# A change to a kernel

A Trainium2 kernel in Tile. Each change is traced through the code before it is run; then its result is given, and at the end why.

## The inputs

From the reference program:

~~~python
D_MODEL = 1024
BATCH = 1
SEQ = 256
DEPTH = 2
GRID_W = 64
CTX_LEN = 256
EPS = 1e-6
CHUNK = 64
F32 = jnp.float32
NA_HEAD_DIM = 64
NA_WIDTH = D_MODEL // 2
NA_HEADS = NA_WIDTH // NA_HEAD_DIM
WIN_ROWS = 8
WIN_COLS = 16
COL_BLOCK = 16
HG_WIDTH = D_MODEL // 2
HG_HEAD_DIM = 128
HG_HEADS = HG_WIDTH // HG_HEAD_DIM
EVEN_IN = 3 * NA_WIDTH + 5 * HG_WIDTH
EVEN_MIX = NA_WIDTH + HG_WIDTH
SSD_INNER = 2 * D_MODEL
SSD_HEAD_DIM = 64
SSD_HEADS = SSD_INNER // SSD_HEAD_DIM
SSD_GROUPS = 4
SSD_STATE = 128
SSD_CONV = 3
SSD_XBC = SSD_INNER + 2 * SSD_GROUPS * SSD_STATE
SSD_IN = SSD_INNER + SSD_XBC + 2 * SSD_HEADS
D_FF = ((8 * D_MODEL // 3 + 127) // 128) * 128
FFN_CONV = 3
N_EVEN = (DEPTH + 1) // 2
N_ODD = DEPTH // 2
kernel_name = 'hybrid_natten_hgrn2_ssd_prefix_dit'
~~~

The reference program's inputs, by name, type and shape:

~~~text
x: float32 [1, 256, 1024]
c: float32 [1, 1024]
ctx: float32 [1, 256, 1024]
c_ctx: float32 [1024]
w_mod: float32 [2, 1024, 6144]
b_mod: float32 [2, 6144]
norm_mix: float32 [2, 1024]
norm_ffn: float32 [2, 1024]
ffn_w_up: float32 [2, 1024, 5632]
ffn_conv_w: float32 [2, 3, 2816]
ffn_conv_b: float32 [2, 2816]
ffn_w_down: float32 [2, 2816, 1024]
hy_w_in: float32 [1, 1024, 4096]
hy_w_out: float32 [1, 1024, 1024]
na_q_gain: float32 [1, 64]
na_k_gain: float32 [1, 64]
na_rpb: float32 [1, 8, 15, 31]
hg_out_gain: float32 [1, 128]
hg_lb_fwd: float32 [3, 512]
hg_lb_bwd: float32 [3, 512]
ssd_w_in: float32 [1, 1024, 5184]
ssd_conv_w: float32 [1, 3, 3072]
ssd_conv_b: float32 [1, 3072]
ssd_dt_bias_fwd: float32 [1, 32]
ssd_dt_bias_bwd: float32 [1, 32]
ssd_a_log_fwd: float32 [1, 32]
ssd_a_log_bwd: float32 [1, 32]
ssd_d: float32 [1, 32]
ssd_norm_gain: float32 [1, 2048]
ssd_w_out: float32 [1, 2048, 1024]
~~~

## The kernel

This version passes the check below. Parts that the changes do not touch are left out, as marked.

~~~python
from contextlib import ExitStack
import numpy as np
import concourse.bass as bass
import concourse.tile as tile
from concourse import mybir
F32 = mybir.dt.float32
F32R = mybir.dt.float32r
I32 = mybir.dt.int32
U8 = mybir.dt.uint8
AF = mybir.ActivationFunctionType
ALU = mybir.AluOpType
AX = mybir.AxisListType
P = 128
T = 512
S = 256
NK = 8
D_FF = 2816
NFF = D_FF // P
FF_CHUNKS = ((0, 8), (8, 7), (15, 7))
EPS = 1e-6
NEG = -1e30
STREAMS = (0, 1)
def cust(ap, off, dims):
    return bass.AP(tensor=ap.tensor, offset=ap.offset + off,
                   ap=[list(ap.ap[0])] + [list(d) for d in dims])
def mod_cols(g, kt):
    if g == 0:
        return kt, 8 + kt
    if g == 2:
        return 24 + kt, 32 + kt
    i = (16 if kt < 4 else 40) + 2 * (kt % 4)
    return i, i + 1
class Net:
    def __init__(self, tc, ctx, ins, out):
        self.tc, self.nc, self.ctx, self.i, self.out = tc, tc.nc, ctx, ins, out
        nc = self.nc
        pool = lambda name, bufs, **kw: ctx.enter_context(tc.tile_pool(name=name, bufs=bufs, **kw))
        self.const = pool("const", 1)
        self.main = pool("main", 1)
        self.w = pool("w", 1)
        self.psA = pool("psA", 3, space=bass.MemoryType.PSUM)
        self.psS = pool("psS", 2, space=bass.MemoryType.PSUM)
        self.psB = pool("psB", 3, space=bass.MemoryType.PSUM)
        self.n = 0
        c = self.const
        def load(name, shape, dt=F32, eng=None):
            t = c.tile(shape, dt, name=f"c_{name}")
            (eng or nc.scalar).dma_start(t, ins[name])
            return t
        self.cc = load("cc", [P, NK, 2], eng=nc.sync)
        self.ident = load("ident", [P, P])
        self.gains = load("gains", [P, 4, NK])
        self.bmod = load("bmod", [P, 2, 48])
        self.h = self.main.tile([P, NK, T], F32, name="h")
        self.ones = c.tile([P, P], F32, name="ones")
        nc.vector.memset(self.ones, 1.0)
        self.eps = c.tile([P, 1], F32, name="eps")
        nc.vector.memset(self.eps, EPS)
        self.modT = c.tile([P, 2, 48, 2], F32, name="modT")
        self.A = c.tile([P, 2, 2, NK, 2], F32, name="A")
        self.pending = []
        s = c.tile([P, NK, 32], F32, name="silu_c")
        nc.vector.memset(s, 0.0)
        nc.scalar.activation(s[:, :, 0:2], self.cc, AF.Silu)
        self.silu_c = s
        self.load = load
    def load_params(self):
        self.small = self.load("small", [P, 32])
        self.fconv = self.load("fconv", [P, 2, NFF, 4])
        self.sconv = self.load("sconv", [P, 24, 4])
    def act_set(self, n, after):
        with self.tc.issue_after(after.ins):
            self.nc.scalar.add_instruction(mybir.InstLoadActFuncSet(
                name=self.nc.get_next_instruction_name(), act_func_set_id=n, engine=mybir.EngineType.Activation,
                ins=[], outs=[]))
    def nm(self, s):
        self.n += 1
        return f"{s}_{self.n}"
    def ps_a(self):
        return self.psA.tile([P, T], F32, tag="a", name=self.nm("a"))
    def ps_s(self):
        return self.psS.tile([P, T], F32, tag="s", name=self.nm("s"))
    def ps_b(self):
        return self.psB.tile([P, T], F32, tag="b", name=self.nm("b"))
    def wsplit(self, src, shape):
        nc = self.nc
        n = shape[1] * shape[2]
        raw = self.w.tile([P, 1024], F32, tag="raw", bufs=5, name=self.nm("raw"))[:, :n]
        nc.sync.dma_start(raw.rearrange("p (a b) -> p a b", a=shape[1]), src)
        hi = self.w.tile([P, 1024], F32R, tag="whi", bufs=4, name=self.nm("whi"))[:, :n]
        lo = self.w.tile([P, 1024], F32R, tag="wlo", bufs=4, name=self.nm("wlo"))[:, :n]
        nc.scalar.copy(hi, raw)
        nc.vector.tensor_tensor(out=lo, in0=raw, in1=hi.bitcast(F32), op=ALU.subtract)
        v = lambda t: t.rearrange("p (a b) -> p a b", a=shape[1])
        return v(hi), v(lo)
    def mm3(self, ps, whi, wlo, xhi, xlo, first, last):
        mm = self.nc.tensor.matmul
        mm(ps, whi, xlo, start=first, stop=False)
        mm(ps, whi, xhi, start=False, stop=False)
        mm(ps, wlo, xhi, start=False, stop=last)
    def proj(self, ps, src, xhi, xlo, k0=0, nk=NK, first=True, last=True, toks=slice(0, T)):
        whi, wlo = self.wsplit(src, [P, nk, P])
        for k in range(nk):
            self.mm3(ps, whi[:, k, :], wlo[:, k, :], xhi[:, k0 + k, toks], xlo[:, k0 + k, toks],
                     first and k == 0, last and k == nk - 1)
    def proj_tm(self, pss, srcs, xhi, xlo, tiles, width):
        kb = 1024 // width
        for b, src in enumerate(srcs):
            whi, wlo = self.wsplit(src, [P, kb, width])
            for kk in range(kb):
                k = b * kb + kk
                for ps, tt in zip(pss, tiles):
                    tok = slice(tt * P, (tt + 1) * P)
                    mm = self.nc.tensor.matmul
                    mm(ps, xhi[:, k, tok], wlo[:, kk, :], start=(k == 0), stop=False)
                    mm(ps, xhi[:, k, tok], whi[:, kk, :], start=False, stop=False)
                    mm(ps, xlo[:, k, tok], whi[:, kk, :], start=False, stop=(k == NK - 1))
    def mod_block(self, l, g, kt, pool=None, bufs=2):
        nc = self.nc
        ps = self.ps_b()
        w = (pool or self.w).tile([P, NK, 2 * P], F32, tag="wm", bufs=bufs, name=self.nm("wm"))
        nc.sync.dma_start(w, self.i["wmod"][l, g, kt])
        for k in range(NK):
            j = k % 4
            nc.tensor.matmul(ps[32 * j:32 * j + 32, :2 * P], self.silu_c[:, k, :], w[:, k, :], start=(k < 4), stop=(k >= 4))
        rows = self.w.tile([P, 2 * P], F32, tag="mrow", bufs=1, name=self.nm("mrow"))
        nc.vector.tensor_copy(rows, ps[:, :2 * P])
        for c in range(2):
            nc.tensor.transpose(ps[:, (2 + c) * P:(3 + c) * P], rows[:, c * P:(c + 1) * P], self.ident)
        i0, i1 = mod_cols(g, kt)
        res = self.w.tile([P, 2, 2], F32, tag="mres", bufs=2, name=self.nm("mres"))
        nc.vector.tensor_reduce(out=res, in_=cust(ps, 2 * P, [[P, 2], [1, 2], [32, 4]]), axis=AX.X, op=ALU.add)
        dst = cust(self.modT[:, l, i0, :], 0, [[(i1 - i0) * 2, 2], [1, 2]])
        bias = cust(self.bmod[:, l, i0:i0 + 1], 0, [[i1 - i0, 2], [0, 2]])
        nc.vector.tensor_tensor(out=dst, in0=res, in1=bias, op=ALU.add)
        if g != 1:
            which = 0 if g == 0 else 1
            nc.vector.tensor_scalar(out=self.A[:, l, which, kt, :], in0=self.modT[:, l, i1, :], scalar1=1.0,
                                    scalar2=self.gains[:, 2 * which + l, kt:kt + 1], op0=ALU.add, op1=ALU.mult)
    def bg(self, n=1):
        for _ in range(n):
            if self.pending:
                self.mod_block(*self.pending.pop(0))
    def mod(self, l, chunk, k, s):
        return self.modT[:, l, chunk * 8 + k, s:s + 1]
    def rsqrt(self, out, ps, n):
        self.nc.scalar.activation(out, ps, AF.Ln, bias=self.eps, scale=1.0 / n)
        self.nc.scalar.activation(out, out, AF.Exp, scale=-0.5)
    def rsqrt_few(self, y, x, n, pool):
        nc = self.nc
        c = y.shape[-1]
        v, t = (pool.tile([P, 4], F32, tag=g, bufs=1, name=self.nm(g))[:, :c] for g in ("rsv", "rst"))
        nc.vector.tensor_scalar(out=v, in0=x, scalar1=1.0 / n, scalar2=EPS, op0=ALU.mult, op1=ALU.add)
        yi = y.bitcast(I32)
        nc.vector.tensor_scalar(out=yi, in0=v.bitcast(I32), scalar1=1, scalar2=None, op0=ALU.logical_shift_right)
        nc.vector.tensor_scalar(out=yi, in0=yi, scalar1=-1.0, scalar2=float(0x5F3759DF), op0=ALU.mult, op1=ALU.add)
        for _ in range(3):
            nc.vector.tensor_tensor(out=t, in0=y, in1=y, op=ALU.mult)
            nc.vector.scalar_tensor_tensor(out=t, in0=t, scalar=-0.5, in1=v, op0=ALU.mult, op1=ALU.mult)
            nc.vector.scalar_tensor_tensor(out=y, in0=t, scalar=1.5, in1=y, op0=ALU.add, op1=ALU.mult)
    def sumsq(self, k, tok):
        nc = self.nc
        n = tok.stop - tok.start
        if k == 0:
            self.acc = self.w.tile([P, T], F32, tag="nacc", bufs=1, name=self.nm("nacc"))[:, :n]
            nc.scalar.activation(self.acc, self.h[:, k, tok], AF.Square)
        else:
            sq = self.w.tile([P, T], F32, tag="nsq", bufs=1, name=self.nm("nsq"))[:, :n]
            nc.scalar.activation(sq, self.h[:, k, tok], AF.Square)
            nc.vector.tensor_tensor(out=self.acc, in0=self.acc, in1=sq, op=ALU.add)
    def norm_r(self, n):
        nc = self.nc
        nt = n // P
        ps = self.ps_b()
        for b in range(nt):
            nc.tensor.matmul(ps[:, b:b + 1], self.acc[:, b * P:(b + 1) * P], self.ones[:, 0:1], start=True, stop=True)
        r = self.w.tile([P, 4], F32, tag="nr", bufs=1, name=self.nm("nr"))[:, :nt]
        self.rsqrt_few(r, ps[:, :nt], 1024, self.w)
        pr = self.ps_b()[:, :n]
        for b in range(nt):
            nc.tensor.matmul(pr[:, b * P:(b + 1) * P], r[:, b:b + 1].to_broadcast([P, P]), self.ident, start=True, stop=True)
        return pr
    def norm_u(self, l, which, k, r, xhi, xlo, streams, pool):
        nc = self.nc
        lo_t = streams[0] * S
        ch_sh = (0, 3)[which]
        t = pool.tile([P, T], F32, tag="nt", bufs=2, name=self.nm("nt"))
        for s in streams:
            tok, rel = slice(s * S, (s + 1) * S), slice(s * S - lo_t, s * S - lo_t + S)
            a, sh = self.A[:, l, which, k, s:s + 1], self.mod(l, ch_sh, k, s)
            nc.vector.scalar_tensor_tensor(out=t[:, rel], in0=self.h[:, k, tok], scalar=a, in1=r[:, rel],
                                           op0=ALU.mult, op1=ALU.mult)
            nc.scalar.activation(xhi[:, k, tok], t[:, rel], AF.Identity, bias=sh)
            nc.vector.scalar_tensor_tensor(out=xlo[:, k, tok], in0=t[:, rel], scalar=sh, in1=xhi[:, k, tok].bitcast(F32),
                                           op0=ALU.add, op1=ALU.subtract)
    def norm_mod(self, l, which, xhi, xlo, streams, pool):
        r = self.norm_r(S * len(streams))
        for k in range(NK):
            self.norm_u(l, which, k, r, xhi, xlo, streams, pool)
    def residual(self, l, chunk, n, ps, streams, final=False):
        for s in streams:
            off = s * S if len(streams) == 2 else 0
            self.nc.vector.scalar_tensor_tensor(
                out=self.h[:, n, s * S:(s + 1) * S], in0=ps[:, off:off + S], scalar=self.mod(l, chunk, n, s),
                in1=self.h[:, n, s * S:(s + 1) * S], op0=ALU.mult, op1=ALU.add)
        if final:
            self.sumsq(n, slice(streams[0] * S, (streams[-1] + 1) * S))
    def split_to(self, hi, lo, src):
        self.nc.scalar.copy(hi, src)
        self.nc.vector.tensor_tensor(out=lo, in0=src, in1=hi.bitcast(F32), op=ALU.subtract)
    def conv3(self, out, ps, cw, nseq):
        nc = self.nc
        nc.scalar.activation(out, ps, AF.Identity, bias=cw[:, 3:4], scale=cw[:, 1:2])
        o = out.rearrange("p (s t) -> p s t", s=nseq)
        a = ps.rearrange("p (s t) -> p s t", s=nseq)
        nc.vector.scalar_tensor_tensor(out=o[:, :, 1:], in0=a[:, :, :S - 1], scalar=cw[:, 0:1], in1=o[:, :, 1:],
                                       op0=ALU.mult, op1=ALU.add)
        nc.vector.scalar_tensor_tensor(out=o[:, :, :S - 1], in0=a[:, :, 1:], scalar=cw[:, 2:3],
                                       in1=o[:, :, :S - 1], op0=ALU.mult, op1=ALU.add)
    def ffn(self, l, streams, xhi, xlo, last):
        nc, tc = self.nc, self.tc
        n = S * len(streams)
        toks = slice(streams[0] * S, (streams[-1] + 1) * S)
        with tc.tile_pool(name=f"ffn{l}", bufs=1) as p:
            self.norm_mod(l, 1, xhi, xlo, streams, p)
            self.bg(4)
            for c, (f0, nf) in enumerate(FF_CHUNKS):
                hh = p.tile([P, NK, n], F32R, tag="hh", name=self.nm("hh"))
                hl = p.tile([P, NK, n], F32R, tag="hl", name=self.nm("hl"))
                for j in range(nf):
# ... lines 231 to 233 left out
                    self.proj(pv, self.i["wup"][l, NFF + f], xhi, xlo, toks=toks)
                    if not last and f % 2 == 1 and f < 8:
                        self.bg()
                    t = p.tile([P, n], F32, tag="t", bufs=2, name=self.nm("t"))
# ... lines 238 to 241 left out
                for m in range(NK):
                    ps = self.ps_a()[:, :n]
                    self.proj(ps, self.i["wdn"][l, m, :, f0:f0 + nf], hh, hl, nk=nf, toks=slice(0, n))
                    self.residual(l, 5, m, ps, streams, not last and c == len(FF_CHUNKS) - 1)
                    if last and c == len(FF_CHUNKS) - 1:
                        nc.scalar.dma_start(self.out[:, m, :], self.h[:, m, S:T])
    def hgrn_consts(self, p):
        nc = self.nc
        x = p.tile([P, 2, 3, 4], F32, name="lbx")
        nc.scalar.dma_start(x, self.i["hg_lb"])
        m = p.tile([P, 2, 4], F32, name="lbm")
        nc.vector.tensor_tensor(out=m, in0=x[:, :, 0], in1=x[:, :, 1], op=ALU.max)
        nc.vector.tensor_tensor(out=m, in0=m, in1=x[:, :, 2], op=ALU.max)
        nc.vector.tensor_tensor(out=x, in0=x, in1=m.unsqueeze(2).to_broadcast([P, 2, 3, 4]), op=ALU.subtract)
        nc.scalar.activation(x, x, AF.Exp)
        o = p.tile([P, 2, 4], F32, name="lbo")
        lb = p.tile([P, 2, 4], F32, name="lb")
        nc.vector.tensor_tensor(out=o, in0=x[:, :, 1], in1=x[:, :, 2], op=ALU.add)
        nc.vector.tensor_tensor(out=m, in0=o, in1=x[:, :, 0], op=ALU.add)
        nc.vector.reciprocal(m, m)
        nc.vector.tensor_tensor(out=lb, in0=x[:, :, 0], in1=m, op=ALU.mult)
        nc.vector.tensor_tensor(out=o, in0=o, in1=m, op=ALU.mult)
        return lb, o
    def hgrn_pair(self, pr, xhi, xlo, p, lb, om, first=None):
        nc = self.nc
# ... lines 267 to 269 left out
        Q = p.tile([P, 2, 2, T], F32, tag="Q", bufs=2, name=self.nm("Q"))
        K = p.tile([P, 2, 2, T], F32, tag="K", bufs=2, name=self.nm("K"))
        f = p.tile([P, 2, 2, T], F32, tag="f", bufs=1, name=self.nm("f"))
        v = p.tile([P, 4, 2, P], F32, tag="v", bufs=2, name=self.nm("v"))
        for kind in range(4):
            for hh in range(2):
                hd = 2 * pr + hh
                if first and 2 * kind + hh < len(first):
                    ps = first[2 * kind + hh]
                else:
                    ps = self.ps_a()
                    self.proj(ps, win[(12, 28, 16, 20)[kind] + hd], xhi, xlo)
                    self.bg()
                if kind == 0:
                    nc.scalar.activation(q[:, hh], ps, AF.Silu)
                elif kind == 1:
                    nc.scalar.activation(gate[:, hh], ps, AF.Silu)
                else:
                    d = kind - 2
                    ff, kk = f[:, 1 - d, hh], K[:, d, hh]
                    nc.scalar.activation(ff, ps, AF.Sigmoid)
                    nc.scalar.activation(kk, ps, AF.Sigmoid, scale=-1.0)
                    nc.vector.tensor_scalar(out=ff, in0=ff, scalar1=om[:, d, hd:hd + 1], scalar2=lb[:, d, hd:hd + 1],
                                            op0=ALU.mult, op1=ALU.add)
                    nc.vector.tensor_scalar(out=kk, in0=kk, scalar1=om[:, d, hd:hd + 1], scalar2=None, op0=ALU.mult)
        pv = [(self.ps_a() if b < 3 else self.ps_s())[:, 0:256] for b in range(4)]
        self.proj_tm(pv, [self.i["wi0"][pr, b] for b in range(2)], xhi, xlo, range(4), 256)
        self.bg(2)
        for tt in range(4):
            nc.scalar.copy(v[:, tt].rearrange("p a b -> p (a b)"), pv[tt])
        att = p.tile([P, 2, 2, 2, S], F32, tag="att", bufs=1, name=self.nm("att"))
        attc = p.tile([P, 8, 32], F32, tag="attc", bufs=1, name=self.nm("attc"))
        blocks = lambda j, nj, t0, nt: cust(att[j:j + nj], t0, [[2 * S, 4], [S + P, 2], [1, nt]])
        flat = lambda t, a: t[:, a].rearrange("p h t -> p (h t)")
        mm = nc.tensor.matmul
        units = [(hh, b) for hh in range(2) for b in range(4)]
        half = lambda t, a, m, h: cust(t[:, a], h * m, [[2 * m, W2 // (2 * m)], [1, m]])
        tot = lambda a, m, h: cust(f[:, a], h * m, [[2 * m, W2 // (2 * m)], [0, m]])
        one = lambda a, m, h: cust(f[:, a], h * m, [[2 * m, W2 // (2 * m)]])
# ... lines 309 to 311 left out
        for m in (0, 1, 2, 4, 8, 16, 32, 64):
            lev = m.bit_length()
            if m < 32:
                kc = p.tile([P, 2, T], F32, tag="kc", bufs=2, name=self.nm("kc"))
# ... lines 316 to 337 left out
            elif m == 32:
# ... lines 339 to 346 left out
                for j in range(4):
                    nc.scalar.copy(blocks(32 * j, 32, 32 * (j ^ 1), 32),
                                   ps[32 * j:32 * j + 32, :256].rearrange("p (a b t) -> p a b t", a=4, b=2))
            else:
                ps = self.ps_b()
                for u, (hh, b) in enumerate(units):
                    for d in (0, 1):
# ... lines 354 to 365 left out
        for hh in range(2):
            ps = self.ps_b()
            for st in STREAMS:
                b0, b1 = slice(st * S, st * S + P), slice(st * S + P, st * S + S)
                o = st * S
                nc.tensor.matmul(ps[:, o:o + P], K[:, 0, hh, b0], Q[:, 1, hh, b1], start=True, stop=True)
                nc.tensor.matmul(ps[:, o + P:o + S], K[:, 1, hh, b1], Q[:, 0, hh, b0], start=True, stop=True)
            nc.scalar.copy(cust(att[:, hh], P, [[2 * S, 2], [1, S]]), ps.rearrange("p (a t) -> p a t", a=2))
        for hh in range(2):
            tf = lambda a, b: f[:, a, hh, b * P:b * P + 1]
            scl = lambda t, s: nc.vector.tensor_scalar(out=t, in0=t, scalar1=s, scalar2=None, op0=ALU.mult)
            scl(Q[:, 1, hh, 3 * P:4 * P], tf(1, 2))
            scl(Q[:, 0, hh, 2 * P:3 * P], tf(0, 3))
            scl(K[:, 0, hh, 0:P], tf(1, 1))
            scl(K[:, 1, hh, P:2 * P], tf(0, 0))
        kT = p.tile([P, 2, 2, 2, P], F32, tag="kT", bufs=1, name=self.nm("kT"))
        Sx = p.tile([P, 2, 2, P], F32, tag="Sx", bufs=1, name=self.nm("Sx"))
        psS = self.ps_b()
        for d in (0, 1):
            ps = self.ps_b()
            for hh in range(2):
                for b in range(2):
                    nc.tensor.transpose(ps[:, (2 * hh + b) * P:(2 * hh + b + 1) * P], K[:, d, hh, b * P:(b + 1) * P],
                                        self.ident)
            nc.scalar.copy(kT[:, d].rearrange("p a b c -> p (a b c)"), ps)
            for hh in range(2):
                for b in range(2):
                    o = (2 * d + hh) * P
                    nc.tensor.matmul(psS[:, o:o + P], kT[:, d, hh, b], v[:, b, hh], start=(b == 0), stop=(b == 1))
        nc.scalar.copy(Sx.rearrange("p a b c -> p (a b c)"), psS)
        for hh in range(2):
            ps = self.ps_b()
            for st in STREAMS:
                o = ps[:, st * S:(st + 1) * S]
                for b in range(2):
                    nc.tensor.matmul(o, v[:, 2 * st + b, hh], att[:, hh, st, b], start=(b == 0),
                                     stop=(b == 1 and st == 0))
                if st == 1:
                    for d in (0, 1):
                        nc.tensor.matmul(o, Sx[:, d, hh], Q[:, 1 - d, hh, S:T], start=False, stop=(d == 1))
            y = self.h[:, 4 + 2 * pr + hh]
            sq = p.tile([P, T], F32, tag="sq", bufs=2, name=self.nm("sq"))
            last = nc.scalar.activation(sq, ps, AF.Square)
            if hh == 0:
                self.act_set(6, last)
            nc.vector.scalar_tensor_tensor(out=y, in0=ps, scalar=self.small[:, 2:3], in1=gate[:, hh],
                                           op0=ALU.mult, op1=ALU.mult)
            pn = self.ps_b()
            nc.tensor.matmul(pn, self.ones, sq, start=True, stop=True)
            self.rsqrt(sq, pn, P)
            nc.vector.tensor_tensor(out=y, in0=y, in1=sq, op=ALU.mult)
    def attention(self, xhi, xlo, mhi, mlo, p):
        nc = self.nc
        win = self.i["win0"]
        qn = p.tile([P, 4, T], F32, name="qn")
        kn = p.tile([P, 4, T], F32, name="kn")
        va = p.tile([P, 4, T], F32, name="va")
        pv = [self.ps_a() if b < 3 else self.ps_s() for b in range(4)]
        self.proj_tm(pv, [self.i["wv0"][b] for b in range(4)], xhi, xlo, range(4), 512)
        self.bg(3)
        for tt in range(4):
            last = nc.scalar.copy(va[:, tt], pv[tt])
        self.act_set(6, last)
        for i in range(4):
            for dst, base, col in ((qn, 0, 0), (kn, 4, 1)):
# ... lines 431 to 433 left out
                sq = p.tile([P, T], F32, tag="sq", bufs=2, name=self.nm("sq"))
                nc.scalar.activation(sq, ps, AF.Square)
                pn = self.ps_b()
                nc.tensor.matmul(pn, self.blk2, sq, start=True, stop=True)
                self.rsqrt(sq, pn, 64)
                nc.vector.scalar_tensor_tensor(out=dst[:, i], in0=ps, scalar=self.qkg[:, col:col + 1], in1=sq,
                                               op0=ALU.mult, op1=ALU.mult)
            for st in (0, 1):
                nkey = 2 if st == 0 else 4
                w = nkey * P
                pTs = []
                for e in range(2):
                    hd, rows = 2 * i + e, slice(64 * e, 64 * e + 64)
                    pT = p.tile([P, 4, S], F32, tag="pT", bufs=3, name=self.nm("pT"))
                    pTs.append(pT)
                    for qt in range(2):
                        ps = self.ps_s()[:, :w]
                        nc.tensor.matmul(ps, qn[rows, i, st * S + qt * P:st * S + (qt + 1) * P], kn[rows, i, :w],
                                         start=True, stop=True)
                        if st == 1:
                            bias = p.tile([P, S], F32, tag="bias", bufs=3, name=self.nm("bias"))
                            nc.sync.dma_start(bias, self.i["bias"][hd, qt])
                            nc.vector.tensor_tensor(out=ps[:, S:], in0=ps[:, S:], in1=bias, op=ALU.add)
                        sm = p.tile([P, 4], F32, tag="sm", bufs=4, name=self.nm("sm"))
                        nc.vector.tensor_reduce(out=sm[:, 0:1], in_=ps, axis=AX.X, op=ALU.max, negate=True)
                        pr = p.tile([P, T], F32, tag="pr", bufs=3, name=self.nm("pr"))[:, :w]
                        nc.scalar.activation(pr, ps, AF.Exp, bias=sm[:, 0:1], accum_out=sm[:, 1:2])
                        nc.vector.reciprocal(sm[:, 2:3], sm[:, 1:2])
                        nc.vector.tensor_scalar(out=pr, in0=pr, scalar1=sm[:, 2:3], scalar2=None, op0=ALU.mult)
                        pt = self.ps_b()[:, :w]
                        for b in range(nkey):
                            nc.tensor.transpose(pt[:, b * P:(b + 1) * P], pr[:, b * P:(b + 1) * P], self.ident)
                        nc.scalar.copy(pT[:, :nkey, qt * P:(qt + 1) * P], pt.rearrange("p (b t) -> p b t", b=nkey))
                po = self.ps_b()
                for b in range(nkey):
                    for e in range(2):
                        hd = 2 * i + e
                        nc.tensor.matmul(po[64 * e:64 * e + 64, :S], va[:, b, hd * 64:(hd + 1) * 64], pTs[e][:, b, :],
                                         start=(b == 0), stop=(b == nkey - 1))
                self.split_to(mhi[:, i, st * S:(st + 1) * S], mlo[:, i, st * S:(st + 1) * S], po[:, :S])
    def hybrid(self, xhi, xlo):
        nc, tc = self.nc, self.tc
        with ExitStack() as es:
            p0 = es.enter_context(tc.tile_pool(name="hy0", bufs=1))
            first = [self.ps_a() if n < 3 else self.ps_s() for n in range(5)]
            with tc.tile_pool(name="nm0", bufs=1) as p:
                for k in range(NK):
                    nc.sync.dma_start(self.h[:, k], self.i["xT"][:, k])
                    self.sumsq(k, slice(0, T))
                r = self.norm_r(T)
                self.mod_block(0, 0, 0, p, 3)
                for k in range(NK):
                    whi, wlo = self.wsplit(self.i["win5"][k], [P, 5, P])
                    if k + 1 < NK:
                        self.mod_block(0, 0, k + 1, p, 3)
                    self.norm_u(0, 0, k, r, xhi, xlo, STREAMS, p)
                    for n in range(5):
                        self.mm3(first[n], whi[:, n], wlo[:, n], xhi[:, k], xlo[:, k], k == 0, k == NK - 1)
            self.load_params()
            self.pending = [(0, 1, k) for k in range(NK)] + [(0, 2, k) for k in range(NK)]
            self.masks = p0.tile([P, 5, 32], U8, name="masks")
            self.id32 = p0.tile([P, 32], F32, name="id32")
            nc.scalar.dma_start(self.id32, self.i["id32"])
            self.blk2 = p0.tile([P, P], F32, name="blk2")
            nc.scalar.dma_start(self.blk2, self.i["blk2"])
            with tc.tile_pool(name="mkw", bufs=1) as p:
                mf = p.tile([P, 5, 32], F32, name="mf")
                nc.scalar.dma_start(mf, self.i["masks"])
                nc.vector.tensor_copy(self.masks, mf)
            lb, om = self.hgrn_consts(p0)
            self.qkg = p0.tile([P, 2], F32, name="qkg")
            nc.vector.tensor_scalar(out=self.qkg[:, 0:1], in0=self.small[:, 0:1], scalar1=0.125, scalar2=None,
                                    op0=ALU.mult)
            nc.vector.tensor_copy(self.qkg[:, 1:2], self.small[:, 1:2])
            with tc.tile_pool(name="hg", bufs=1) as p:
                for pr in range(2):
                    self.hgrn_pair(pr, xhi, xlo, p, lb, om, first if pr == 0 else None)
            p = es.enter_context(tc.tile_pool(name="na", bufs=1))
            mhi = p.tile([P, 4, T], F32R, name="mhi")
            mlo = p.tile([P, 4, T], F32R, name="mlo")
            self.attention(xhi, xlo, mhi, mlo, p)
            for i in range(4, NK):
                self.split_to(xhi[:, i], xlo[:, i], self.h[:, i])
            nc.sync.dma_start(self.h, self.i["xT"])
            self.bg(16)
            self.pending = [(1, g, k) for g in (0, 2, 1) for k in range(NK)]
            for n in range(NK):
                ps = self.ps_a()
                whi, wlo = self.wsplit(self.i["wo0"][n], [P, NK, P])
                for c, k in enumerate((4, 5, 6, 7, 0, 1, 2, 3)):
                    hi, lo = (xhi, xlo) if k >= 4 else (mhi, mlo)
                    self.mm3(ps, whi[:, k], wlo[:, k], hi[:, k], lo[:, k], c == 0, c == 7)
                self.residual(0, 2, n, ps, STREAMS, True)
    def ssd(self, xhi, xlo):
        nc, tc = self.nc, self.tc
        with ExitStack() as es:
            with tc.tile_pool(name="nm1", bufs=1) as pn:
                self.norm_mod(1, 0, xhi, xlo, STREAMS, pn)
            self.bg(4)
            p = es.enter_context(tc.tile_pool(name="dec", bufs=1))
            dec = self.ssd_decays(xhi, xlo, p)
            self.bg(4)
            p = es.enter_context(tc.tile_pool(name="ssd", bufs=1))
            yhi = p.tile([P, 16, S], F32R, name="yhi")
            ylo = p.tile([P, 16, S], F32R, name="ylo")
            for g in range(4):
                self.ssd_group(g, xhi, xlo, p, dec, yhi, ylo)
                self.bg(1)
            for n in range(NK):
                ps = self.ps_a()[:, :S]
                for b in range(2):
                    self.proj(ps, self.i["wo1"][n, b], yhi, ylo, k0=8 * b, first=(b == 0), last=(b == 1),
                              toks=slice(0, S))
                self.residual(1, 2, n, ps, (1,), True)
    def ssd_decays(self, xhi, xlo, p):
        nc, tc = self.nc, self.tc
        d = {}
        keep = lambda name, shape: p.tile(shape, F32, name=name)
        d["cbc"] = nc.dram_tensor("cum_scratch", [2, 2, 32, P], F32, kind="Internal").ap()
# ... lines 553 to 560 left out
        d["maskL"] = p.tile([P, P], U8, name="maskL")
        with tc.tile_pool(name="decw", bufs=1) as q:
            tri = q.tile([P, 6, P], F32, name="tri")
            nc.scalar.dma_start(tri, self.i["tri"])
            nc.vector.tensor_copy(d["maskL"], tri[:, 4, :].bitcast(F32))
            MID_F, MID_B, LE, GE, GT, LT = range(6)
            ps = self.ps_a()
            self.proj(ps, self.i["wdt"], xhi, xlo)
            bias, alog = self.small[:, 3:4], self.small[:, 4:5]
            tl = lambda n: q.tile([P, T], F32, name=n)
            ab, e, l, t, rl = tl("ab"), tl("e"), tl("l"), tl("t"), tl("rl")
            nc.scalar.activation(ab, ps, AF.Abs, bias=bias)
            nc.scalar.activation(rl, ps, AF.Relu, bias=bias)
            nc.scalar.activation(e, ab, AF.Exp, scale=-1.0)
            nc.scalar.activation(l, e, AF.Ln, bias=1.0)
            ts = nc.vector.tensor_scalar
            tt = nc.vector.tensor_tensor
            ts(out=t, in0=e, scalar1=-0.25, scalar2=1.0 / 3, op0=ALU.mult, op1=ALU.add)
            tt(out=t, in0=t, in1=e, op=ALU.mult)
            nc.vector.scalar_tensor_tensor(out=t, in0=t, scalar=-0.5, in1=e, op0=ALU.add, op1=ALU.mult)
            nc.vector.scalar_tensor_tensor(out=t, in0=t, scalar=1.0, in1=e, op0=ALU.add, op1=ALU.mult)
            mk = q.tile([P, T], U8, name="mk")
            ts(out=mk, in0=e, scalar1=1.0 / 64, scalar2=None, op0=ALU.is_lt)
            nc.vector.copy_predicated(l, mk, t)
            tt(out=l, in0=l, in1=rl, op=ALU.add)
            av = q.tile([P, 1], F32, name="av")
            nc.vector.memset(av, 1.0)
            nc.scalar.activation(av[64:P], alog[64:P], AF.Exp)
            ts(out=av[64:P], in0=av[64:P], scalar1=-1.0, scalar2=None, op0=ALU.mult)
            ts(out=l, in0=l, scalar1=av, scalar2=None, op0=ALU.mult)
            pt = self.ps_b()
            for b in range(4):
                nc.tensor.transpose(pt[:, b * P:(b + 1) * P], l[:, b * P:(b + 1) * P], self.ident)
            tok = q.tile([P, 4, 4, 32], F32, name="tokdt")
            nc.vector.tensor_copy(tok.rearrange("p a b c -> p (a b c)"), pt)
            dt = lambda b, dr: tok[:, b, dr, :]
            la = lambda b, dr: tok[:, b, 2 + dr, :]
            mm = nc.tensor.matmul
            pc = self.ps_b()
            for dr in (0, 1):
                for b in (0, 1):
                    o = (dr * 2 + b) * P
                    mm(pc[0:32, o:o + P], la(2 + b, dr), tri[:, (MID_F, MID_B)[dr], :], start=True, stop=True)
            cT = q.tile([32, 4, P], F32, name="cT")
            nc.vector.tensor_copy(cT.rearrange("p a b -> p (a b)"), pc[0:32, :])
            nc.sync.dma_start(d["cbc"].rearrange("d b h t -> h (d b) t"), cT)
            pk = self.ps_b()
            for x in range(4):
                nc.tensor.transpose(pk[:, x * 32:(x + 1) * 32], cT[:, x, :], self.ident[0:32, 0:32])
            ld = q.tile([P, 2, 2, 32], F32, name="ld")
            for dr in (0, 1):
                ts(out=ld[:, dr], in0=tok[:, 2:4, dr, :], scalar1=1e-37, scalar2=None, op0=ALU.max)
            nc.scalar.activation(ld, ld, AF.Ln)
            tt(out=d["alpha"], in0=ld, in1=pk[:, 0:128].rearrange("p (a b c) -> p a b c", a=2, b=2), op=ALU.subtract)
            pe = self.ps_b()
            for dr in (0, 1):
                for b in (0, 1):
                    o = (dr * 2 + b) * 32
                    mm(pe[:, o:o + 32], tri[:, (LE, GE)[dr], :], la(2 + b, dr), start=True, stop=True)
            nc.scalar.activation(d["expc"].rearrange("p a b c -> p (a b c)"), pe[:, 0:128], AF.Exp)
            pw = self.ps_b()
            mm(pw[:, 0:32], tri[:, GT, :], la(2, 0), start=True, stop=True)
            mm(pw[:, 32:64], tri[:, LT, :], la(3, 1), start=True, stop=True)
# ... lines 624 to 628 left out
            tt(out=d["wl"][:, 1], in0=d["wl"][:, 1], in1=dt(3, 1), op=ALU.mult)
            px = self.ps_b()
            mm(px[:, 0:32], tri[:, GT, :], la(0, 0), start=True, stop=False)
            mm(px[:, 0:32], self.ones, la(1, 0), start=False, stop=True)
# ... lines 633 to 637 left out
            for dr in (0, 1):
                tt(out=d["wc"][:, dr], in0=d["wc"][:, dr], in1=tok[:, 0:2, dr, :], op=ALU.mult)
            nc.vector.tensor_copy(d["dtB"], tok[:, 2:4, 1, :])
        return d
    def ssd_group(self, g, xhi, xlo, p, d, yhi, ylo):
        nc = self.nc
        win = self.i["win1"]
        mm = nc.tensor.matmul
        tt = nc.vector.tensor_tensor
        tl = lambda shape, tag, bufs=1: p.tile(shape, F32, tag=tag, bufs=bufs, name=self.nm(tag))
        hs = slice(g * 8, g * 8 + 8)
        xt = tl([P, 4, 4, P], "xt")
        Bt = tl([P, 4, P], "Bt")
        BT = tl([P, T], "BT")
        CT = tl([P, S], "CT")
        for i in range(6):
            idx = (16 + g, 20 + g, *(4 * g + c for c in range(4)))[i]
            n, toks = (S, slice(S, T)) if i == 1 else (T, slice(0, T))
            ps = self.ps_a()[:, :n]
            self.proj(ps, win[idx], xhi, xlo, toks=toks)
# ... lines 658 to 740 left out
    def run(self):
        xhi = self.main.tile([P, NK, T], F32R, name="xhi")
        xlo = self.main.tile([P, NK, T], F32R, name="xlo")
        self.hybrid(xhi, xlo)
        self.ffn(0, STREAMS, xhi, xlo, False)
        self.ssd(xhi, xlo)
        self.ffn(1, (1,), xhi, xlo, True)
# ... lines 748 to 751 left out
    masks = np.stack([((s32 // (2 * m) == t32 // (2 * m)) & (s32 // m != t32 // m)) for m in (1, 2, 4, 8, 16)], 1)
# ... lines 753 to 762 left out
def _bias_index():
    q = np.arange(S)
    r, c = q // 64, q % 64
    dr = r[None, :] - r[:, None] + 7
    dc = c[None, :] - c[:, None] + 15
    start = np.clip(c - 8, 0, 48)[:, None]
    inside = (c[None, :] >= start) & (c[None, :] < start + 16)
    return np.where(inside, dr * 31 + np.clip(dc, 0, 30), 15 * 31)
# ... lines 771 to 812 left out
def kernel(**inputs):
# ... lines 814 to 818 left out
    ins = {k: nc.dram_tensor(f"in_{k}", v.shape, mybir.dt.from_np(v.dtype), kind="ExternalInput").ap()
           for k, v in arrays.items()}
    out = nc.dram_tensor("out_h", (P, NK, S), F32, kind="ExternalOutput").ap()
# ... lines 822 to 827 left out
~~~

## The check

Each version is built for the chip and then run in the instruction-level simulator with its race detector on. The run must end, and the outputs must be finite and agree with the reference within bounds. A version can fail by a data race, a semaphore race, a deadlock, NaN or inf, wrong values, a read of memory that it has not written, or a refusal by the build. The simulator fills memory that was never written with NaN and refuses most reads of bytes that still belong to an earlier tile. Tile gives a tile its slot at its first write; tiles of one tag take their slots in the order in which the code first writes them, while other ready work may be reordered; a deadlock over slots is found when the kernel is built. The race detector takes semaphore waits and drains, with what follows from them, as order. Queue order serves between TensorE's matmuls and transposes, except in the row-tile case below; on another engine it does not order a compute instruction's write after an earlier compute instruction's read, whatever the distance. It also counts as data races, when nothing orders them, two engines on one PSUM bank and 32-partition quadrant, reads included; two matmuls from different row tiles of one tiling mode into one bank and quadrant; and two Pool instructions in which different Q7 cores both read or both write the same 16 partitions, the cores being counted from each operand's start partition. A wait on an engine's compute instruction covers its earlier compute instructions. Most reads of SBUF or PSUM bytes last written under another tensor's name are refused, padding included.

## Change 1, to the kernel above

~~~diff
--- before.py
+++ after.py
@@ -20,6 +20,7 @@
 EPS = 1e-6
 NEG = -1e30
 STREAMS = (0, 1)
+BATCH = 4
 def cust(ap, off, dims):
     return bass.AP(tensor=ap.tensor, offset=ap.offset + off,
                    ap=[list(ap.ap[0])] + [list(d) for d in dims])
@@ -59,9 +60,9 @@
         self.modT = c.tile([P, 2, 48, 2], F32, name="modT")
         self.A = c.tile([P, 2, 2, NK, 2], F32, name="A")
         self.pending = []
-        s = c.tile([P, NK, 32], F32, name="silu_c")
+        s = c.tile([P, NK, 38], F32, name="silu_c")
         nc.vector.memset(s, 0.0)
-        nc.scalar.activation(s[:, :, 0:2], self.cc, AF.Silu)
+        nc.scalar.activation(s[:, :, 6:8], self.cc, AF.Silu)
         self.silu_c = s
         self.load = load
     def load_params(self):
@@ -115,28 +116,37 @@
                     mm(ps, xhi[:, k, tok], wlo[:, kk, :], start=(k == 0), stop=False)
                     mm(ps, xhi[:, k, tok], whi[:, kk, :], start=False, stop=False)
                     mm(ps, xlo[:, k, tok], whi[:, kk, :], start=False, stop=(k == NK - 1))
-    def mod_block(self, l, g, kt, pool=None, bufs=2):
-        nc = self.nc
-        ps = self.ps_b()
+    def mod_block(self, l, g, k0, n, m, pool=None, bufs=2):
+        nc = self.nc
+        if m == 0:
+            self.mps = self.ps_b()
+        ps = self.mps
         w = (pool or self.w).tile([P, NK, 2 * P], F32, tag="wm", bufs=bufs, name=self.nm("wm"))
-        nc.sync.dma_start(w, self.i["wmod"][l, g, kt])
+        nc.sync.dma_start(w, self.i["wmod"][l, g, k0 + m])
         for k in range(NK):
             j = k % 4
-            nc.tensor.matmul(ps[32 * j:32 * j + 32, :2 * P], self.silu_c[:, k, :], w[:, k, :], start=(k < 4), stop=(k >= 4))
+            nc.tensor.matmul(ps[32 * j:32 * j + 32, :2 * P], self.silu_c[:, k, 6 - 2 * m:38 - 2 * m], w[:, k, :],
+                             start=(m == 0 and k < 4), stop=(m == n - 1 and k >= 4))
+        if m < n - 1:
+            return
         rows = self.w.tile([P, 2 * P], F32, tag="mrow", bufs=1, name=self.nm("mrow"))
         nc.vector.tensor_copy(rows, ps[:, :2 * P])
         for c in range(2):
             nc.tensor.transpose(ps[:, (2 + c) * P:(3 + c) * P], rows[:, c * P:(c + 1) * P], self.ident)
-        i0, i1 = mod_cols(g, kt)
-        res = self.w.tile([P, 2, 2], F32, tag="mres", bufs=2, name=self.nm("mres"))
-        nc.vector.tensor_reduce(out=res, in_=cust(ps, 2 * P, [[P, 2], [1, 2], [32, 4]]), axis=AX.X, op=ALU.add)
-        dst = cust(self.modT[:, l, i0, :], 0, [[(i1 - i0) * 2, 2], [1, 2]])
-        bias = cust(self.bmod[:, l, i0:i0 + 1], 0, [[i1 - i0, 2], [0, 2]])
-        nc.vector.tensor_tensor(out=dst, in0=res, in1=bias, op=ALU.add)
+        i0, i1 = mod_cols(g, k0)
+        dc, dm = i1 - i0, 2 if g == 1 else 1
+        res = self.w.tile([P, 2, 8], F32, tag="mres", bufs=2, name=self.nm("mres"))[:, :, :2 * n]
+        nc.vector.tensor_reduce(out=res, in_=cust(ps, 2 * P, [[P, 2], [1, 2 * n], [32, 4]]), axis=AX.X, op=ALU.add)
+        dst = cust(self.modT[:, l, i0, :], 0, [[2 * dc, 2], [2 * dm, n], [1, 2]])
+        bias = cust(self.bmod[:, l, i0:i0 + 1], 0, [[dc, 2], [dm, n], [0, 2]])
+        nc.vector.tensor_tensor(out=dst, in0=res.rearrange("p c (m s) -> p c m s", s=2), in1=bias, op=ALU.add)
         if g != 1:
             which = 0 if g == 0 else 1
-            nc.vector.tensor_scalar(out=self.A[:, l, which, kt, :], in0=self.modT[:, l, i1, :], scalar1=1.0,
-                                    scalar2=self.gains[:, 2 * which + l, kt:kt + 1], op0=ALU.add, op1=ALU.mult)
+            nc.vector.scalar_tensor_tensor(
+                out=self.A[:, l, which, k0:k0 + n, :], in0=self.modT[:, l, i1:i1 + n, :], scalar=1.0,
+                in1=cust(self.gains[:, 2 * which + l, k0:k0 + 1], 0, [[1, n], [0, 2]]), op0=ALU.add, op1=ALU.mult)
+    def queue(self, l, groups, size):
+        self.pending += [(l, g, k0, size, m) for g in groups for k0 in range(0, NK, size) for m in range(size)]
     def bg(self, n=1):
         for _ in range(n):
             if self.pending:
@@ -480,17 +490,19 @@
                 for k in range(NK):
                     nc.sync.dma_start(self.h[:, k], self.i["xT"][:, k])
                     self.sumsq(k, slice(0, T))
+                for m in range(2):
+                    self.mod_block(0, 0, m, 1, 0, p, 5)
                 r = self.norm_r(T)
-                self.mod_block(0, 0, 0, p, 3)
+                mods = [(0, 0, k0, n, m) for k0, n in ((2, 2), (4, 4)) for m in range(n)]
                 for k in range(NK):
                     whi, wlo = self.wsplit(self.i["win5"][k], [P, 5, P])
-                    if k + 1 < NK:
-                        self.mod_block(0, 0, k + 1, p, 3)
+                    for a in mods[k:k + 1]:
+                        self.mod_block(*a, p, 5)
                     self.norm_u(0, 0, k, r, xhi, xlo, STREAMS, p)
                     for n in range(5):
                         self.mm3(first[n], whi[:, n], wlo[:, n], xhi[:, k], xlo[:, k], k == 0, k == NK - 1)
             self.load_params()
-            self.pending = [(0, 1, k) for k in range(NK)] + [(0, 2, k) for k in range(NK)]
+            self.queue(0, (1, 2), BATCH)
             self.masks = p0.tile([P, 5, 32], U8, name="masks")
             self.id32 = p0.tile([P, 32], F32, name="id32")
             nc.scalar.dma_start(self.id32, self.i["id32"])
@@ -516,7 +528,7 @@
                 self.split_to(xhi[:, i], xlo[:, i], self.h[:, i])
             nc.sync.dma_start(self.h, self.i["xT"])
             self.bg(16)
-            self.pending = [(1, g, k) for g in (0, 2, 1) for k in range(NK)]
+            self.queue(1, (0, 2, 1), BATCH)
             for n in range(NK):
                 ps = self.ps_a()
                 whi, wlo = self.wsplit(self.i["wo0"][n], [P, NK, P])
~~~

### Trace

**Step 1. The hunks, in order.**
- Header: adds the constant `BATCH = 4`.
- `__init__`: `silu_c` grows from `[P, NK, 32]` to `[P, NK, 38]`, and the SiLU result moves to columns 6:8.
- `mod_block`: takes `k0, n, m`. One psB tile, `self.mps`, lives across the n calls of a batch, and the weight window slides by 2m. The tail (`mrow`, two transposes, reduce, bias, `A`) runs only at m = n-1. `mres` becomes `[P, 2, 8]`, and `A` is written by `scalar_tensor_tensor`.
- `queue`: builds five-field pending entries.
- `hybrid`, norm phase: blocks 0 and 1 go ahead of `norm_r`. Batches of 2 and 4 follow, one call per k, and tag `wm` has 5 buffers.
- `hybrid`, pending lists: both use `queue`.

**Step 2. The window.** The slice is `self.silu_c[:, k, 6 - 2 * m:38 - 2 * m]`. For m = 0 it is 6:38 and the SiLU pair falls on window columns 0, 1. For m = 1 it is 4:36 with the pair on 2, 3. For m = 3 it is 0:32 with the pair on 6, 7. Each slice is 32 wide and inside 38. The other columns come from `memset(s, 0.0)`, so block m adds only to rows 2m, 2m+1 of each quadrant.

**Step 3. Accumulation flags.** Is any group restarted? With n = 4, `start=(m == 0 and k < 4)` is true for k = 0..3 of the first call, once in each of quadrants 0..3. Every later matmul adds. The Trainium skill's PSUM page states that a first matmul clears the written bits of its bank only in the quadrants that it writes, so quadrant j keeps its sum while the others start. All contractions use 128 partitions, so no two row tiles meet. The transposes into columns 256:512 come after the copy of columns 0:256 and need no old sum. The flags hold.

**Step 4. The tail's indices.** After the transposes, column 32j + 2m + s of each half holds quadrant j, block m, stream s. The reduce pattern `[[P, 2], [1, 2 * n], [32, 4]]` sums over j into `[P, 2, 2n]`. For n = 4 that is 8 values per half, which `mres` holds.

For g = 0, i0 = k0 and i1 = 8 + k0, so dc = 8 and `dst` steps 16, 2, 1. Those are columns k0+m and 8+k0+m. For g = 1 with k0 = 4, i0 = 40 and i1 = 41, so dc = 1 and dm = 2, giving pairs 40/41, 42/43 and on to 46/47. These match `mod_cols`.

The `A` operation computes (modT + 1) times gain over n blocks and two streams, with a zero-step read on the gain. All its operands are in SBUF on VectorE, and the reduce has one PSUM input. The arithmetic agrees with the old form.

**Step 5. PSUM slots.** Can an open `mps` starve psB, which has 3 slots? In the norm phase, `pr` from `norm_r` and one `mps` are live, which makes two. In the printed part of `hgrn_pair`, `psS`, one transpose tile and an open `mps` make three, and the transpose tile is freed by its own copy to `kT`. The closing pair `ps`, `pn` plus `mps` is also three. The lines left out of `hgrn_pair` and `ssd_group` may hold more tiles; that is not decided here.

**Step 6. Pending counts.** For layer 0, the first pair runs 3 + 2 = 5 calls, the second 8 + 2 = 10, and `attention` opens with `bg(3)`. The sixteenth call closes the last batch there, ahead of the residual that needs group 1. For layer 1, `ffn` runs 4 plus those at f = 1, 3, 5, 7, which is 8, so group 0 is complete before `ssd` normalises. Two `bg(4)` in `ssd` finish group 2. Part of group 1 depends on lines of `ssd_group` left out.

**Step 7. Norm phase, trip by trip.** `mods` is built from `((2, 2), (4, 4))`, giving
index 0: (k0=2, n=2, m=0); 1: (2, 2, 1); 2: (4, 4, 0); 3: (4, 4, 1); 4: (4, 4, 2); 5: (4, 4, 3).
The loop takes `mods[k:k + 1]`, one entry per trip, and then calls `norm_u(0, 0, k, ...)`. Is block k finished by its own trip?
- Before the loop, blocks 0 and 1 run with n = 1, so each tail runs.
- k = 0: index 0, no tail. `norm_u` needs block 0, which is done.
- k = 1: index 1, m = 1 = n-1, so the tail writes blocks 2, 3. `norm_u` needs block 1, done.
- k = 2: index 2 opens the batch of four. `norm_u` needs block 2, done.
- k = 3: index 3, m = 1. `norm_u` needs block 3, done.
- k = 4: index 4, m = 2, and `if m < n - 1: return` leaves the call. `norm_u` needs block 4, which has no tail yet.
- k = 5: index 5, m = 3, and the tail writes blocks 4..7, after trip 4 was already traced.

**Step 8. Does anything else write block 4 earlier?** `norm_u` for k = 4 reads `self.A[:, l, which, k, s:s + 1]` = `A[:, 0, 0, 4, s]` and `self.mod(l, ch_sh, k, s)` = `modT[:, 0, 4, s]`. `A` and `modT` are tiles of the constant pool with no memset. Their writers are only the tail of `mod_block`; by then it has filled blocks 0..3 of this group. The tile has its slot from those writes, so the read of block 4 touches bytes that nothing has written.

Could Tile order the later write first? Its dependencies follow the traced order: the write at trip 5 comes after the read and is held behind it as a write after read. No schedule supplies the data. In the old code `self.mod_block(0, 0, k + 1, p, 3)` at trip k finished block k+1 one trip early, so the read was always covered.

**Step 9. Remaining places.** Tag `wm` in `nm0` goes from 3 to 5 buffers of 8 KiB, 16 KiB more per partition. The printed tiles live in that phase come to roughly 170 KiB, well below the 208 KiB that the skill's SBUF page gives as usable. `mres` and `silu_c` grow by bytes.

**Step 10. Forecast.** The batching arithmetic, flags and windows hold. The schedule of the batch of four is one trip too late for k = 4, and this is met on every schedule, early in the kernel. The first `scalar_tensor_tensor` of `norm_u` at k = 4 should take its scalar from never-written bytes of `A`. NaN would follow downstream, but the unwritten read is the earlier event. Slot starvation in unprinted lines ranks below it as only possible.

Verdict before the run: it reads memory that it has not written, or goes out of bounds (chance of passing: 3 in 100).

### Result

The version read memory that it had not written, or went out of bounds.

~~~text
RuntimeError: Attempt to read data for sbuf tensor A_87 (id: 14) accessed memory that's uninitialized
~~~

## Trying a fix

Steps 7 and 8 found this fault: sbuf tensor `A_87` is the tile `A`, whose block 4 has no writer before trip 4. The repair here traces the sixth entry of `mods` by that trip; two entries per trip do so and keep both batches.

~~~diff
--- before.py
+++ after.py
@@ -497,5 +497,5 @@
                 for k in range(NK):
                     whi, wlo = self.wsplit(self.i["win5"][k], [P, 5, P])
-                    for a in mods[k:k + 1]:
+                    for a in mods[2 * k:2 * k + 2]:
                         self.mod_block(*a, p, 5)
                     self.norm_u(0, 0, k, r, xhi, xlo, STREAMS, p)
~~~

Trip 0 finishes blocks 2 and 3, and trip 2 finishes blocks 4 to 7 before its `norm_u`, so every block is written before it is read. Still one batch is open at a time beside `pr`, within the three psB slots, and no tile is added. The failing version was already built, so slots in the later phases are likely sound; a fault behind the first one remains possible. A pass is likely. Chance of passing: 88 in 100.

The patched version passed the check.

The run confirms that the patch cures the fault: the check passes with both batches kept, though the patched version was not run on a chip. It adds no order beyond the write before the read. It gives up the spread of one `mod_block` call per trip: trips 0 to 2 now carry two each, and trips 3 to 7 none. The printed code shows no other place to mend.

## Why change 1 failed

Most reads of a tile, this one among them, must follow a write of the same bytes of that tile in traced order; the rule comes from the message and the code. Before the change, each `mod_block` call ran its own tail, a trip ahead of the `norm_u` that used it. A chip would be harmed too (not run), since the code multiplies by whatever the SBUF held and the true scale arrives afterwards.

The trace in hindsight. The forecast was right, and steps 7 and 8 decided it.

Step 6 is false in "Part of group 1 depends on lines of `ssd_group` left out". The printed calls cover all 24 entries: 8 in the first `ffn`, 8 in the two `bg(4)` of `ssd`, 4 from `self.bg(1)` in the group loop, and 4 from `self.bg(4)` in the last `ffn`. The first batch of group 1 fills columns 16 to 23, ahead of the residual with chunk 2.

Step 5's doubt over slots in unprinted lines is settled: the failing version was built and reached a read in simulation, and the patched version passed.

To carry over. When per-block work is batched, write down for each trip which call runs the tail and check that it is traced before the first read of each block that it writes.
